# A change to a kernel

A Trainium2 kernel in Tile. Each change is traced through the code before it is run; then its result is given, and at the end why.

## The inputs

From the reference program:

~~~python
D_MODEL = 1024
BATCH = 1
SEQ = 512
DEPTH = 2
N_MEM = 256
EPS = 1e-6
MOBA_HEADS = 8
MOBA_HEAD_DIM = 64
MOBA_BLOCK = 256
MOBA_TOPK = 3
MOBA_Q_CHUNK = 64
A_WIDTH = MOBA_HEADS * MOBA_HEAD_DIM
POOL_WINDOWS = (2, 4, 8, 16)
POOL_GROUP = 128
POOL_WIDTH = POOL_GROUP * len(POOL_WINDOWS)
EV_IN = 3 * A_WIDTH + POOL_WIDTH
EV_MIX = A_WIDTH + POOL_WIDTH
SGU_GROUPS = 4
SGU_GROUP = 128
SGU_CHUNK = 128
SGU_WIDTH = SGU_GROUPS * SGU_GROUP
DN_HEADS = 4
DN_HEAD_DIM = 128
DN_WIDTH = DN_HEADS * DN_HEAD_DIM
DN_CONV = 4
DN_CHUNK = 64
OD_SPLITS = [2 * SGU_WIDTH, 2 * SGU_WIDTH + 3 * DN_WIDTH,
             2 * SGU_WIDTH + 4 * DN_WIDTH, 2 * SGU_WIDTH + 4 * DN_WIDTH + DN_HEADS]
OD_IN = 2 * SGU_WIDTH + 4 * DN_WIDTH + 2 * DN_HEADS
OD_MIX = SGU_WIDTH + DN_WIDTH
XATTN_HEADS = 4
XATTN_HEAD_DIM = D_MODEL // XATTN_HEADS
D_FF = 256 * ((8 * D_MODEL // 3 + 255) // 256)
FFN_CONV = 3
N_EVEN = (DEPTH + 1) // 2
N_ODD = DEPTH // 2
~~~

The reference program's inputs, by name, type and shape:

~~~text
x: float32 [1, 512, 1024]
mem: float32 [1, 256, 1024]
mem_norm: float32 [1024]
norm_mix: float32 [2, 1024]
norm_xattn: float32 [2, 1024]
norm_ffn: float32 [2, 1024]
ev_w_in: float32 [1, 1024, 2048]
pool_w: float32 [1, 4, 128, 128]
pool_scale: float32 [1, 512]
ev_w_out: float32 [1, 1024, 1024]
od_w_in: float32 [1, 1024, 3080]
sgu_ln_g: float32 [1, 512]
sgu_ln_b: float32 [1, 512]
sgu_w: float32 [1, 4, 128, 128]
sgu_b: float32 [1, 4, 128]
dn_conv: float32 [1, 4, 1536]
dn_a_log: float32 [1, 4]
dn_dt_bias: float32 [1, 4]
dn_norm_g: float32 [1, 128]
od_w_out: float32 [1, 1024, 1024]
xattn_wq: float32 [2, 1024, 1024]
xattn_wkv: float32 [2, 1024, 2048]
xattn_wo: float32 [2, 1024, 1024]
ffn_w_up: float32 [2, 1024, 5632]
ffn_conv: float32 [2, 3, 5632]
ffn_w_down: float32 [2, 2816, 1024]
final_norm: float32 [1024]
~~~

## The kernel

This version passes the check below. Parts that the changes do not touch are left out, as marked.

~~~python
from collections import deque
from contextlib import ExitStack
import concourse.bass as bass
import concourse.tile as tile
from concourse import mybir
F32 = mybir.dt.float32
F32R = mybir.dt.float32r
I32 = mybir.dt.int32
BF16 = mybir.dt.bfloat16
AF = mybir.ActivationFunctionType
ALU = mybir.AluOpType
AX = mybir.AxisListType.X
PSUM = bass.MemoryType.PSUM
P = 128
S = 512
D = 1024
KT = D // P
TT = S // P
M = 256
EPS = 1e-6
DFF = 2816
FT = DFF // P
SPLIT = 5
PB = 2
WB = 3, 3, 2
KB = 2
FILL_QT = 7
FILL_AV = 6
FILL_INV = 2.7
FILL_LEV = 1.5
FILL_SCAN = 2
THIRDS = ((0, 8), (8, 15), (15, 22))
POOL_WINDOWS = (2, 4, 8, 16)
def f32(ap):
    return ap.bitcast(F32)
class Kernel:
    def __init__(self, ctx, tc, ins, out, dumps=None):
        self.ctx, self.tc, self.nc = ctx, tc, tc.nc
        self.i, self.out, self.dumps = ins, out, dumps or {}
        pool = lambda name, bufs, **kw: ctx.enter_context(tc.tile_pool(name=name, bufs=bufs, **kw))
        self.const = pool("const", 1)
        self.hp = pool("hp", 1)
        self.xp = pool("xp", KT)
        self.wraw = pool("wraw", WB[0])
        self.wsp = pool("wsp", WB[1])
        self.wk = pool("wk", 2)
        self.small = pool("small", 2)
        self.uid = 0
        self.ps_mm = pool("ps_mm", 4, space=PSUM)
        self.ps_sc = pool("ps_sc", 2, space=PSUM)
        self.ps_pt = pool("ps_pt", 2, space=PSUM)
        self.kvp = pool("kvp", 1)
        self.queue = deque()
    def later(self, *gens):
        self.queue.extend(gens)
    def fill(self, amount):
        while amount > 0 and self.queue:
            done = next(self.queue[0], None)
            if done is None:
                self.queue.popleft()
            else:
                amount -= done
    def finish_gen(self, gen):
        while gen in self.queue:
            self.fill(1)
    def drain(self):
        while self.queue:
            self.fill(1)
    def n(self, s):
        self.uid += 1
        return f"{s}_{self.uid}"
    def mm(self):
        return self.ps_mm.tile([P, 512], F32, tag="mm", name=self.n("mm"))
    def sc(self):
        return self.ps_sc.tile([P, 512], F32, tag="sc", name=self.n("sc"))
    def pt(self):
        return self.ps_pt.tile([P, 512], F32, tag="pt", name=self.n("pt"))
    def tmp(self, shape=(P, S), tag="t", bufs=None, dt=F32, pool=None):
        return (pool or self.wk).tile(list(shape), dt, tag=tag, bufs=bufs, name=self.n(tag))
    def tiny(self, w, tag, bufs=2):
        return self.small.tile([P, w], F32, tag=tag, bufs=bufs, name=self.n(tag))
    def split(self, h, l, src, scale=None, sub=None):
        nc = self.nc
        if scale is None:
            nc.scalar.copy(h, src)
            (sub or nc.vector).tensor_sub(l, src, f32(h))
        else:
            nc.scalar.activation(h, src, AF.Copy, scale=scale)
            nc.vector.scalar_tensor_tensor(l, src, scale, f32(h), op0=ALU.mult, op1=ALU.subtract)
    def mm3(self, ps, lh, ll, rh, rl, start, stop):
        t = self.nc.tensor
        t.matmul(ps, lh, rh, start=start, stop=False)
        t.matmul(ps, lh, rl, start=False, stop=False)
        t.matmul(ps, ll, rh, start=False, stop=stop)
    def fetch(self, src):
        raw = self.wraw.tile([P, 1024], F32, tag="raw", name=self.n("wr"))
        self.nc.sync.dma_start(raw[:, :src.shape[-1]], src)
        return raw
    def wload(self, src, sub=None, raw=None, parts=1):
        nc = self.nc
        cols = src.shape[-1]
        raw = raw or self.fetch(src)
        h = self.wsp.tile([P, 1024], F32R, tag="wh", name=self.n("wh"))
        l = self.wsp.tile([P, 1024], F32R, tag="wl", bufs=WB[2], name=self.n("wl"))
        for c in range(0, cols, cols // parts):
            q = slice(c, c + cols // parts)
            nc.scalar.copy(h[:, q], raw[:, q])
        sub, w = (sub or nc.gpsimd), (M if sub is None else 2 * S)
        for c in range(0, cols, w):
            q = slice(c, min(c + w, cols))
            sub.tensor_sub(l[:, q], raw[:, q], f32(h[:, q]))
        return h, l
    def proj_low_last(self, src, xs):
        h, l = self.wload(src)
        ps, t, K = self.mm(), self.nc.tensor, len(xs)
        for k, (xh, xl) in enumerate(xs):
            c = slice(k * P, (k + 1) * P)
            t.matmul(ps, h[:, c], xh, start=k == 0, stop=False)
            t.matmul(ps, h[:, c], xl, start=False, stop=False)
        for k, (xh, _) in enumerate(xs):
            t.matmul(ps, l[:, k * P:(k + 1) * P], xh, start=False, stop=k == K - 1)
        return ps
    def proj(self, src, xs, n=S, sub=None, between={}):
        h, l = self.wload(src, sub)
        ps = self.mm()
        for k, (xh, xl) in enumerate(xs):
            if k in between:
                between[k]()
            c = slice(k * P, (k + 1) * P)
            self.mm3(ps[:, :n], h[:, c], l[:, c], xh, xl, k == 0, k == len(xs) - 1)
        return ps
    def proj_late(self, srcs, xs):
        ws = [(*self.wload(src), self.mm()) for src in srcs]
        K = len(xs)
        for ks in (range(K - 1), range(K - 1, K)):
            for h, l, ps in ws:
                for k in ks:
                    c = slice(k * P, (k + 1) * P)
                    self.mm3(ps, h[:, c], l[:, c], *xs[k], k == 0, k == K - 1)
        return [ps for _, _, ps in ws]
    def proj_gen(self, src, xs, done, n=S, sub=None):
        h, l = self.wload(src, sub)
        ps = self.mm()
        for k, (xh, xl) in enumerate(xs):
            c = slice(k * P, (k + 1) * P)
            self.mm3(ps[:, :n], h[:, c], l[:, c], xh, xl, k == 0, k == len(xs) - 1)
            if k == len(xs) - 1:
                done(ps)
            yield n / S
    def proj_tok_gen(self, srcs, xs, nt, done, sub=None):
        ps = [self.mm() for _ in range(nt)]
        for m, src in enumerate(srcs):
            h, l = self.wload(src, sub)
            for j in range(2):
                k = 2 * m + j
                xh, xl = xs[k]
                c = slice(j * 512, (j + 1) * 512)
                for t in range(nt):
                    q = slice(t * P, t * P + P)
                    self.mm3(ps[t], xh[:, q], xl[:, q], h[:, c], l[:, c], k == 0, k == KT - 1)
                    if k == KT - 1:
                        done(t, ps[t])
                    yield 1
    def proj_tok(self, srcs, xs, nt=TT, sub=None, raws=(), banks=None):
        ps = banks or [self.mm() for _ in range(nt)]
        for m, src in enumerate(srcs):
            h, l = self.wload(src, sub, *((raws[m], 2) if m < len(raws) else ()))
            for j in range(2):
                k = 2 * m + j
                xh, xl = xs[k]
                c = slice(j * 512, (j + 1) * 512)
                for t in range(nt):
                    q = slice(t * P, (t + 1) * P)
                    self.mm3(ps[t], xh[:, q], xl[:, q], h[:, c], l[:, c], k == 0, k == KT - 1)
        return ps
    def rsqrt(self, v, w, tag):
        nc = self.nc
        iv = self.small.tile([P, w], I32, tag="rsq_i", name=self.n("rsqi"))
        r = self.tiny(w, "rsq_r")
        nc.vector.tensor_scalar(iv, v.bitcast(I32), 1, None, op0=ALU.logical_shift_right)
        nc.vector.tensor_scalar(r.bitcast(I32), iv, -1, 0x5F3759DF, op0=ALU.mult, op1=ALU.add)
        for it in range(3):
            a = self.tiny(w, "rsq_a")
            nc.vector.tensor_mul(a, r, r)
            b = self.tiny(w, "rsq_b")
            nc.vector.scalar_tensor_tensor(b, v, -0.5, a, op0=ALU.mult, op1=ALU.mult)
            r2 = self.tiny(w, tag if it == 2 else "rsq_r")
            nc.vector.scalar_tensor_tensor(r2, b, 1.5, r, op0=ALU.add, op1=ALU.mult)
            r = r2
        return r
    def norm_begin(self, gain):
        self.g, self.acc, self.xs = gain, self.tmp(tag="acc", bufs=1), [None] * KT
    def norm_tile(self, k):
        nc = self.nc
        h = self.h[k]
        xh = self.xp.tile([P, S], F32R, tag="xh", name=self.n("xh"))
        xl = self.xp.tile([P, S], F32R, tag="xl", name=self.n("xl"))
        self.split(xh, xl, h, scale=self.g[:, k:k + 1])
        self.xs[k] = (xh, xl)
        self.sumsq(h, slice(0, S), k == 0)
    def sumsq(self, h, q, first):
        nc, acc = self.nc, self.acc[:, q]
        if first:
            nc.scalar.square(acc, h)
        else:
            sq = self.tmp(tag="sq")[:, q]
            nc.scalar.square(sq, h)
            nc.vector.tensor_add(acc, acc, sq)
    def norm_end(self, nt=TT, acc=None, more=None):
        nc, accs = self.nc, [acc or self.acc] + ([] if more is None else [more])
        ps = self.pt()
        for t in range(nt):
            for n, a in enumerate(accs):
                nc.tensor.matmul(ps[:, 2 * t:2 * t + 2], a[:, t * P:(t + 1) * P], self.ones2, start=n == 0,
                                 stop=n == len(accs) - 1)
        v = self.tiny(nt, "nv")
        nc.vector.tensor_scalar(v, ps[:, :2 * nt].rearrange("p (t o) -> p t o", o=2)[:, :, 0], 1.0 / D, EPS,
                                op0=ALU.mult, op1=ALU.add)
        return self.rsqrt(v, nt, "rstd")
    def norm_around(self, srcs, xs):
        got = {}
        def sums():
            got["r"] = self.norm_end()
        def row():
            got["rb"] = self.norm_row(got["r"])
        ps = self.proj(srcs[0], xs, between={KT - 1: sums}), self.proj(srcs[1], xs, between={6: row})
        return ps, got["r"], got["rb"]
    def norm_row(self, r):
        return self.row_bc(r, TT, self.tmp(tag="acc", bufs=1))
    def row_ps(self, r, nt):
        pb = self.pt()
        for t in range(nt):
            self.nc.tensor.transpose(pb[:, t * P:(t + 1) * P], r[:, t:t + 1].to_broadcast([P, P]), self.ident)
        return pb
    def row_bc(self, r, nt, out):
        pb = self.row_ps(r, nt)
        self.nc.scalar.copy(out[:, :nt * P], pb[:, :nt * P])
        return out
    def add_h(self, n, ps):
        self.nc.vector.tensor_add(self.h[n], self.h[n], ps)
    def act_tile(self):
        h = self.act.tile([P, S], F32R, tag="ah", name=self.n("ah"))
        l = self.act.tile([P, S], F32R, tag="al", name=self.n("al"))
        return h, l
    def dump(self, name):
        if name in self.dumps:
            for k in range(KT):
                self.nc.sync.dma_start(self.dumps[name][k * P:(k + 1) * P, :], self.h[k])
    def setup(self):
        nc, i, c = self.nc, self.i, self.const
        self.hall = self.hp.tile([P, KT, S], F32, name="h")
        self.h = [self.hall[:, k, :] for k in range(KT)]
        self.gains = c.tile([P, 8, KT], F32, name="gains")
        nc.scalar.dma_start(self.gains, i["gains"])
        self.first = []
        for k in range(KT):
            if k < 6:
                if k % 2 == 0:
                    self.first.append(self.wraw.tile([P, 1024], F32, tag="raw", name=self.n("wr")))
                q = slice(k % 2 * 512, k % 2 * 512 + 512)
                nc.sync.dma_start(self.first[-1][:, q], i["ev_wv"][k // 2][:, q])
            nc.sync.dma_start(self.h[k], i["xT"][k * P:(k + 1) * P, :])
        self.mem_r = c.tile([P, 2], F32, name="mem_r")
        self.kv_tiles(0)
        nc.gpsimd.memset(self.mem_k[:, :2], 0.0)
        ps = self.pt()
        for _ in range(2):
            nc.tensor.matmul(ps, self.mem_k[:, 0, :P], self.mem_k[:, :2].rearrange("p k m -> p (k m)"), start=True,
                             stop=True)
        warm = c.tile([P, 1], F32, name="warm")
        nc.gpsimd.memset(warm, 0.0)
        nc.scalar.activation(warm, warm, AF.Exp)
        self.ident_r = c.tile([P, P], F32R, name="ident")
        self.ident = f32(self.ident_r)
        nc.gpsimd.memset(self.ident, 1.0)
        nc.gpsimd.affine_select(out=self.ident_r, in_=self.ident, compare_op=ALU.is_equal, fill=0.0, base=0,
                                pattern=[[1, P]], channel_multiplier=-1)
        self.ones2 = c.tile([P, 2], F32, name="ones2")
        nc.gpsimd.memset(self.ones2, 1.0)
        self.pscale = c.tile([P, 4], F32, name="pscale")
        nc.scalar.dma_start(self.pscale, i["pool_scale"])
    def gain(self, j):
        return self.gains[:, j, :]
    def even(self):
        nc, tc, i = self.nc, self.tc, self.i
        with ExitStack() as st:
            self.act = st.enter_context(tc.tile_pool(name="act_e", bufs=KT))
            ep = st.enter_context(tc.tile_pool(name="ep", bufs=2))
            e1 = st.enter_context(tc.tile_pool(name="e1", bufs=1))
            mp = st.enter_context(tc.tile_pool(name="mem0", bufs=1))
            mask = e1.tile([P, S], BF16, name="mask")
            nc.gpsimd.memset(mask, 0.0)
            nc.gpsimd.affine_select(out=mask[:, 384:], in_=mask[:, 384:], compare_op=ALU.is_ge, fill=-1e30, base=0,
                                    pattern=[[-1, P]], channel_multiplier=1)
            icnt = e1.tile([P, 16], F32, name="icnt")
            for t in range(16):
                nc.gpsimd.memset(icnt[:, t:t + 1], 1.0 / (t + 1))
            self.norm_begin(self.gain(0))
            for k in range(KT):
                self.norm_tile(k)
            xs = self.xs
            st.enter_context(tc.manual_schedule(engines={mybir.EngineType.PE}))
            W = i["ev_w"]
            pv = self.proj_tok([i["ev_wv"][m] for m in range(4)], xs, raws=self.first,
                               banks=[self.sc(), self.sc(), self.mm(), self.mm()])
            self.mem_load(0)
            first, r, rb = self.norm_around((W[4], W[0]), xs)
            cq = self.tiny(TT, "cq", 1)
            ncq = self.tiny(TT, "ncq", 1)
            nc.vector.tensor_scalar(cq, r, 0.125, None, op0=ALU.mult)
            nc.vector.tensor_scalar(ncq, r, -0.125, None, op0=ALU.mult)
            vs = [None] * TT
            for t in (2, 3, 0, 1):
                vv = e1.tile([P, 4, 2, 2, 64], F32R, tag=f"vv{t}", name=f"vv{t}")
                v4 = pv[t].rearrange("p (r h d) -> p r h d", h=2, d=64)
                for hh in range(2):
                    self.split(vv[:, :, hh, hh], vv[:, :, hh, 1 - hh], v4[:, :, hh], scale=r[:, t:t + 1])
                vs[t] = vv
            b_out, poolw, pooled_t = [], {}, {}
            def pooled(g, w, ps):
                pf = self.tmp(tag="kf", bufs=3)
                nc.vector.tensor_mul(pf, ps, rb)
                cur, sh = pf, 1
                while sh < w:
                    nx = self.tmp(tag="sq")
                    nc.vector.tensor_copy(nx[:, :sh], cur[:, :sh])
                    nc.vector.tensor_add(nx[:, sh:], cur[:, sh:], cur[:, :S - sh])
                    cur, sh = nx, 2 * sh
                po = ep.tile([P, S], F32, tag="po", bufs=1, name=self.n("po"))
                nc.vector.scalar_tensor_tensor(po[:, w:], cur[:, w:], 1.0 / w, pf[:, w:], op0=ALU.mult,
                                               op1=ALU.subtract)
                nc.vector.tensor_mul(po[:, :w], cur[:, :w], icnt[:, :w])
                nc.vector.tensor_sub(po[:, :w], po[:, :w], pf[:, :w])
                pooled_t[g] = po
                poolw[g] = ep.tile([P, P], F32, tag="poolw", bufs=1, name=self.n("poolw"))
                nc.scalar.dma_start(poolw[g], i["pool_w"][:, g, :])
            def pool_tail(g):
                y = self.mm()
                nc.tensor.matmul(y, poolw[g], pooled_t[g], start=True, stop=True)
                bh, bl = self.act_tile()
                self.split(bh, bl, y, scale=self.pscale[:, g:g + 1])
                b_out.append((bh, bl))
                yield 1
            def pool_gen(g):
                return self.proj_gen(W[8 + g], xs, lambda ps: pooled(g, POOL_WINDOWS[g], ps))
            kq = {n: [None] * 4 for n in range(4)}
            def keys(pr, ps):
                kf = self.tmp(tag="kf", bufs=3)
                nc.vector.tensor_mul(kf, ps, rb)
                kh, kl = (ep.tile([P, S], F32R, tag=t, bufs=KB, name=self.n(t)) for t in ("kh", "kl"))
                self.split(kh, kl, kf)
                kq[pr][:2] = kh, kl
            def queries(pr, ps):
                qh, ql = (ep.tile([P, S], F32R, tag=t, bufs=KB, name=self.n(t)) for t in ("qh", "ql"))
                self.split(qh, ql, ps)
                kq[pr][2:] = qh, ql
            def kq_gens(pr):
                return [self.proj_gen(W[4 + pr], xs, lambda ps: keys(pr, ps)),
                        self.proj_gen(W[pr], xs, lambda ps: queries(pr, ps))]
            a_out = []
            def attend(pr):
                kh, kl, qh, ql = kq[pr]
                ah, al = self.act_tile()
                a_out.append((ah, al))
                rows = [slice(0, 64), slice(64, P)]
                pts = [(ep.tile([P, 3, S], F32R, tag="pth", bufs=PB, name=self.n("pth")),
                        ep.tile([P, 3, S], F32R, tag="ptl", bufs=PB, name=self.n("ptl"))) for _ in range(2)]
                def scores(qt):
                    nk = (qt + 1) * P
                    q = slice(qt * P, qt * P + P)
                    ss = [self.sc() for _ in range(2)]
                    for n, (x, y) in enumerate(((qh, kh), (qh, kl), (ql, kh))):
                        for s, w in zip(ss, rows):
                            nc.tensor.matmul(s[:, :nk], x[w, q], y[w, :nk], start=n == 0, stop=n == 2)
                    ps_ = []
                    for s in ss:
                        mx = self.tiny(1, "mx", 4)
                        nc.vector.tensor_tensor_reduce(out=s[:, :nk], in0=s[:, :nk], in1=mask[:, S - nk:], scale=1.0,
                                                       scalar=-3e38, op0=ALU.add, op1=ALU.max, accum_out=mx)
                        nb = self.tiny(1, "nb", 4)
                        nc.vector.tensor_scalar(nb, mx, ncq[:, qt:qt + 1], None, op0=ALU.mult)
                        p = self.tmp(tag="p", bufs=2, pool=ep)
                        sm = self.tiny(1, "sm", 4)
                        nc.scalar.activation(p[:, :nk], s[:, :nk], AF.Exp, bias=nb, scale=cq[:, qt:qt + 1],
                                             accum_out=sm)
                        rs = self.tiny(1, "rs", 4)
                        nc.vector.reciprocal(rs, sm)
                        nc.scalar.activation(p[:, :nk], p[:, :nk], AF.Copy, scale=rs)
                        ps_.append(p)
                    return ps_
                def turn(qt, ps_):
                    q = slice(qt * P, qt * P + P)
                    for p, (pth, ptl) in zip(ps_, pts):
                        t_ = self.pt()
                        for kt in range(qt + 1):
                            nc.tensor.transpose(t_[:, kt * P:(kt + 1) * P], p[:, kt * P:(kt + 1) * P], self.ident)
                        n = min(qt + 1, 3)
                        self.split(pth[:, :n, q], ptl[:, :n, q],
                                   t_[:, :n * P].rearrange("p (k q) -> p k q", q=P))
                        if qt == 3:
                            self.split(pth[:, 1, :P], ptl[:, 1, :P], t_[:, 3 * P:])
                for qt in range(TT):
                    ps_ = scores(qt)
                    self.fill(FILL_QT + (4 if (pr, qt) == (0, 3) else 0))
                    turn(qt, ps_)
                yield
                af = self.tmp(tag="kf", bufs=3)
                for hh, (w, (pth, ptl)) in enumerate(zip(rows, pts)):
                    o = self.mm()
                    for kt in range(TT):
                        a, b = (kt, slice(kt * P, S)) if kt < 3 else (1, slice(0, P))
                        v = vs[kt][:, pr, hh].rearrange("p j d -> p (j d)")
                        for j, pt in enumerate((pth, ptl)):
# ... lines 414 to 421 left out
            parts = self.mem_split(
                lambda k: (mp.tile([P, S], F32R, name=f"mh{k}"), mp.tile([P, S], F32R, name=f"ml{k}")))
            def step(gen):
                yield next(gen)
            def mem_part(kind, n):
                if not hasattr(self, "mem_gen"):
                    self.mem_gen = dict(zip("kv", self.mem_gens(0)))
                yield from self.mem_gen[kind][n]
            def mixed(gen, small, at):
                for n, u in enumerate(gen):
                    yield u
                    if n in at:
                        next(small)
            mk_ = [mem_part("k", n) for n in range(KT)]
            plan = [[step(rms)] + kq_gens(1)[1:] + [mixed(pool_gen(0), parts, (1, 4, 7)), mixed(mem_part("v", 0), parts, (2, 6))],
# ... lines 437 to 441 left out
            for pr in range(4):
                need = kq_gens(pr + 1) if 0 < pr < 3 else plan[0][1:2] if pr == 0 else []
                self.later(*need * (pr > 0), *plan[pr])
                steps = attend(pr)
# ... lines 446 to 452 left out
    def out_proj(self, W, xs, gain):
        self.norm_begin(gain)
        for n in range(KT):
            ps = self.proj(W[n], xs)
            self.add_h(n, ps)
            self.norm_tile(n)
    def mem_load(self, layer):
        if layer:
            self.kv_tiles(layer)
        self.nc.sync.dma_start(self.mem_x, self.i["memT"])
    def kv_tiles(self, layer):
        self.mem_k = self.kvp.tile([P, KT, M], F32, tag="mk", name=f"mk{layer}")
        self.mem_v = self.kvp.tile([P, 2, 2, 512], F32, tag="mv", name=f"mv{layer}")
        self.mem_x = self.mem_v.rearrange("p t h f -> p (t h f)").rearrange("p (k m) -> p k m", k=KT)
    def mem_rms(self):
        nc, mk = self.nc, self.mem_k
        for k in range(0, KT, 2):
            nc.scalar.square(mk[:, k:k + 2], self.mem_x[:, k:k + 2])
        w = KT // 2
        while w:
            nc.vector.tensor_add(mk[:, :w], mk[:, :w], mk[:, w:2 * w])
            w //= 2
        yield 0
        nc.vector.tensor_copy(self.mem_r, self.norm_end(2, acc=mk[:, 0]))
        yield 0
    def mem_split(self, new):
# ... lines 479 to 482 left out
        for k in range(0, KT, 2):
            for j in range(k, k + 2):
                mt = self.mem_x[:, j]
                nc.vector.scalar_tensor_tensor(mt, mt, self.gain(6)[:, j:j + 1], mem_b, op0=ALU.mult, op1=ALU.mult)
            mh, ml = new(k)
            self.split(mh, ml, self.mem_x[:, k:k + 2].rearrange("p k m -> p (k m)"))
            self.ms += [(mh[:, :M], ml[:, :M]), (mh[:, M:], ml[:, M:])]
            yield 0
    def mem_gens(self, layer, sub=None):
        nc, i, mk, mv, ms = self.nc, self.i, self.mem_k, self.mem_v, self.ms
        def key(n):
            return self.proj_gen(i["xk"][layer, n], ms, lambda ps: nc.scalar.copy(mk[:, n, :], ps[:, :M]), M, sub)
        def value(hf):
            return self.proj_tok_gen([i["xv"][layer, hf, m] for m in range(4)], ms, 2,
                                     lambda t, ps: nc.scalar.copy(mv[:, t, hf, :], ps), sub)
        return [key(n) for n in range(KT)], [value(hf) for hf in range(2)]
    def xattn(self, layer):
# ... lines 500 to 502 left out
        with ExitStack() as st:
            self.act = st.enter_context(tc.tile_pool(name=f"act_x{layer}", bufs=KT))
            kv = st.enter_context(tc.tile_pool(name=f"kv{layer}", bufs=1))
            ap = st.enter_context(tc.tile_pool(name=f"ap{layer}", bufs=2))
            o_out = []
            def queries(hd):
                qs = []
                for d in range(2):
                    ps = self.proj(wq[2 * hd + d], xs)
                    qh = ap.tile([P, S], F32R, tag=f"qh{d}", name=self.n("xqh"))
                    ql = ap.tile([P, S], F32R, tag=f"ql{d}", name=self.n("xql"))
                    self.split(qh, ql, ps)
                    qs.append((qh, ql))
                return qs
            first = queries(0)
            r = self.norm_end()
            c = self.tiny(TT, "xc", 1)
            ncq = self.tiny(TT, "xnc", 1)
            nc.vector.tensor_scalar(c, r, 1.0 / 16, None, op0=ALU.mult)
            nc.vector.tensor_scalar(ncq, r, -1.0 / 16, None, op0=ALU.mult)
            ks, vs = [], [[None] * 2 for _ in range(2)]
            for n in range(KT):
                kh = kv.tile([P, M], F32R, name=f"xkh{n}")
                kl = kv.tile([P, M], F32R, name=f"xkl{n}")
                self.split(kh, kl, self.mem_k[:, n, :])
                ks.append((kh, kl))
            for hf in range(2):
                for t in range(2):
                    vh = kv.tile([P, 512], F32R, name=f"xvh{hf}{t}")
                    vl = kv.tile([P, 512], F32R, name=f"xvl{hf}{t}")
# ... lines 533 to 536 left out
            for hd in range(4):
                qs, nxt = nxt, queries(hd + 1) if hd < 3 else None
                pp = [self.pt() for _ in range(2)]
                for t2 in range(2):
                    s = self.sc()
                    for u in range(2):
                        t = 2 * t2 + u
                        q = slice(t * P, t * P + P)
                        for d in range(2):
                            self.mm3(s[:, u * M:(u + 1) * M], qs[d][0][:, q], qs[d][1][:, q], *ks[2 * hd + d],
                                     d == 0, d == 1)
                    mx = self.tiny(2, "xmx")
                    nc.vector.reduce_max(mx, s.rearrange("p (u m) -> p u m", u=2), axis=AX)
                    nb = self.tiny(2, "xnb")
                    nc.vector.tensor_mul(nb, mx, ncq[:, 2 * t2:2 * t2 + 2])
                    sm = self.tiny(2, "xsm")
                    p = self.tmp(tag="xp", bufs=2, pool=ap)
                    for u in range(2):
                        t = 2 * t2 + u
                        nc.scalar.activation(p[:, u * M:(u + 1) * M], s[:, u * M:(u + 1) * M], AF.Exp,
                                             bias=nb[:, u:u + 1], scale=c[:, t:t + 1], accum_out=sm[:, u:u + 1])
                    rs = self.tiny(2, "xrs")
                    nc.vector.reciprocal(rs, sm)
                    for u in range(2):
                        t = 2 * t2 + u
                        nc.vector.tensor_scalar(p[:, u * M:(u + 1) * M], p[:, u * M:(u + 1) * M], rs[:, u:u + 1], None,
                                                op0=ALU.mult)
                        for m in range(2):
                            nc.tensor.transpose(pp[m][:, t * P:(t + 1) * P], p[:, u * M + m * P:u * M + (m + 1) * P],
                                                self.ident)
                ps_ = []
                for m in range(2):
                    ph = ap.tile([P, S], F32R, tag=f"xph{m}", name=self.n("xph"))
                    pl = ap.tile([P, S], F32R, tag=f"xpl{m}", name=self.n("xpl"))
# ... lines 571 to 582 left out
    def ffn(self, layer, gain):
# ... lines 584 to 586 left out
        with ExitStack() as st:
            self.act = st.enter_context(tc.tile_pool(name=f"act_f{layer}", bufs=KT))
            fp = st.enter_context(tc.tile_pool(name=f"fp{layer}", bufs=2))
            cw = fp.tile([P, 2 * FT, 3], F32, tag="cw", name=f"cw{layer}", bufs=1)
# ... lines 591 to 593 left out
            for th, (a, b) in enumerate(THIRDS):
                acts = []
                for j in range(a, b):
                    ys = []
                    for part in range(2):
                        ps = self.proj(up[j, part], xs) if j else first[part]
                        hf = fp.tile([P, S], F32, tag=f"hf{part}", name=self.n("hf"))
                        nc.vector.tensor_mul(hf, ps, rb)
# ... lines 602 to 604 left out
                        for tap in (1, 0):
                            sh = 2 - tap
                            nc.vector.scalar_tensor_tensor(y[:, sh:], hf[:, :S - sh], w[:, tap:tap + 1], y[:, sh:],
                                                           op0=ALU.mult, op1=ALU.add)
                        ys.append(y)
                    sg = fp.tile([P, S], F32, tag="sg", name=self.n("sg"))
# ... lines 611 to 624 left out
                for n in range(KT):
                    ps = head[n] if n < 2 else (self.proj_low_last if n == 2 else self.proj)(srcs[n], acts)
                    self.add_h(n, ps)
                    if last:
                        self.norm_tile(n)
                off += (b - a) * P
    def odd(self):
        nc, tc, i = self.nc, self.tc, self.i
        W = i["od_w"]
        xs = self.xs
        with ExitStack() as st:
            st.enter_context(tc.manual_schedule(engines={mybir.EngineType.PE, mybir.EngineType.Pool}))
            dn = st.enter_context(tc.tile_pool(name="dn", bufs=1))
            self.act = st.enter_context(tc.tile_pool(name="act_o", bufs=4))
            op = st.enter_context(tc.tile_pool(name="op", bufs=1))
            o2 = st.enter_context(tc.tile_pool(name="o2", bufs=2))
            b8 = st.enter_context(tc.tile_pool(name="b8", bufs=1))
            dp = st.enter_context(tc.tile_pool(name="dram", bufs=1, space=bass.MemoryType.DRAM))
            def big(name, tag=None, dt=F32, shape=(P, 4, 4, P)):
                return (dn if tag in ("A", "B") else b8).tile(list(shape), dt, tag=tag or name, name=name)
            lng = op.tile([P, 4], F32, name="lng")
            nc.scalar.dma_start(lng, i["ln_g"])
            sgw = op.tile([P, 4, P], F32, name="sgw")
            nc.scalar.dma_start(sgw, i["sgu_w"])
            sgb = op.tile([P, 4, P], F32, name="sgb")
            nc.scalar.dma_start(sgb.rearrange("p g t -> p (g t)"), i["sgu_b"].to_broadcast([P, 512]))
            dconv = op.tile([P, 12, 4], F32, name="dconv")
            nc.scalar.dma_start(dconv, i["dn_conv"])
            alog = op.tile([P, 4], F32, name="alog")
            nc.scalar.dma_start(alog, i["a_log"].to_broadcast([P, 4]))
            dtb = op.tile([P, 4], F32, name="dtb")
            nc.scalar.dma_start(dtb, i["dt_bias"].to_broadcast([P, 4]))
            ng = op.tile([P, 1], F32, name="ng")
            nc.scalar.dma_start(ng, i["dn_norm_g"])
            wba = op.tile([P, KT, 8], F32, name="wba")
            nc.scalar.dma_start(wba, i["w_ba"])
            ones = self.ones2[:, 0:1].to_broadcast([P, P])
            def tri(name, strict, upper, dt=F32):
                t = op.tile([P, P], dt, name=name)
                s = 1 if upper else -1
                nc.gpsimd.memset(f32(t), 1.0)
                nc.gpsimd.affine_select(out=t, in_=f32(t), compare_op=ALU.is_gt if strict else ALU.is_ge, fill=0.0,
                                        base=0, pattern=[[s, P]], channel_multiplier=-s)
                return t
            def conv_silu(tile_no, ps, out):
                hf = self.tmp(tag="kf", bufs=3)
                nc.vector.tensor_mul(hf, ps, rb)
                w = dconv[:, tile_no, :]
                y = self.pt()
                nc.scalar.activation(y, hf, AF.Copy, scale=w[:, 3:4])
                for tap in (2, 1, 0):
                    sh = 3 - tap
                    nc.vector.scalar_tensor_tensor(y[:, sh:], hf[:, :S - sh], w[:, tap:tap + 1], y[:, sh:],
                                                   op0=ALU.mult, op1=ALU.add)
                nc.scalar.activation(out, y, AF.Silu)
            t16 = lambda name, tag=None: op.tile([P, 4, 4], F32, tag=tag or name, name=name)
# ... lines 681 to 700 left out
            def key(hd):
                return self.proj_gen(W[4 + hd], xs,
                                     lambda ps: conv_silu(4 + hd, ps, kT[:, hd].rearrange("p c t -> p (c t)")))
            vts, qT = {}, big("qT")
            def value(hd):
                def done(ps):
                    vts[hd] = self.tmp(tag="kf", bufs=3)
                    conv_silu(8 + hd, ps, vts[hd])
                return self.proj_gen(W[8 + hd], xs, done)
            def value_turn(hd):
                pk = self.pt()
                for c in range(4):
                    nc.tensor.transpose(pk[:, c * P:(c + 1) * P], vts[hd][:, c * P:(c + 1) * P], self.ident)
                for c in range(4):
                    nc.scalar.activation(Dv[:, c, hd, :], pk[:, c * P:(c + 1) * P], AF.Copy, scale=rki[:, c, hd:hd + 1])
            def query(hd):
                return self.proj_gen(W[hd], xs, lambda ps: conv_silu(hd, ps, qT[:, hd].rearrange("p c t -> p (c t)")))
            def query_turn(hd):
                pk = self.pt()
                for c in range(4):
                    nc.tensor.transpose(pk[:, c * P:(c + 1) * P], qT[:, hd, c, :], self.ident)
                sq = self.tmp(tag="sq")
                nc.scalar.square(sq, pk)
                nc.vector.reduce_sum(nq[:, :, hd], sq.rearrange("p (c d) -> p c d", c=4), axis=AX)
            def query_key(hd):
                pk = self.sc()
                for c in range(4):
                    nc.tensor.matmul(pk[:, c * P:(c + 1) * P], kT[:, hd, c, :], qT[:, hd, c, :], start=True, stop=True)
                nc.vector.tensor_mul(E[:, :, hd, :], E[:, :, hd, :], ph4(pk))
            gn = big("gn")
            def gate():
                return self.proj_tok_gen(
                    [i["od_wg"][m] for m in range(4)], xs, TT,
                    lambda t, ps: nc.scalar.activation(gn[:, t].rearrange("p h d -> p (h d)"), ps, AF.Silu,
                                                       scale=r[:, t:t + 1]))
            got = {}
            parts = self.mem_split(lambda k: self.act_tile())
            def gate_parts():
                for n, u in enumerate(gate()):
                    yield u
                    if n in (11, 16, 21, 26, 31):
                        next(parts)
            def mem_part(kind, n):
                if not got:
                    next(parts, None)
                    got["k"], got["v"] = self.mem_gens(1)
                yield from got[kind][n]
# ... lines 748 to 763 left out
            def rows(gen, t):
                gen = parts_of.setdefault("v", gen)
                for _ in range(4):
                    u = next(gen, None)
                    if u is None:
                        return
                    yield u
# ... lines 771 to 781 left out
            bt = op.tile([P, 4, 8], F32, name="bt")
# ... lines 783 to 786 left out
            nc.scalar.activation(beta, bt[:, :, 0:4], AF.Exp, scale=-1.0)
            nc.vector.tensor_scalar(beta, beta, 1.0, None, op0=ALU.add)
            nc.vector.reciprocal(beta, beta)
            av, e_, u_, d_, l_, z_, g_ = (t16(x) for x in ("av", "e_", "u_", "d_", "l_", "z_", "g_"))
            ea = op.tile([P, 4], F32, name="ea")
# ... lines 792 to 794 left out
            nc.scalar.activation(e_, e_, AF.Exp, scale=-1.0)
            nc.vector.tensor_scalar(u_, e_, 1.0, None, op0=ALU.add)
            nc.vector.tensor_scalar(d_, u_, 1.0, None, op0=ALU.subtract)
            nc.scalar.activation(l_, u_, AF.Ln)
            nc.vector.tensor_scalar(z_, d_, 0.0, None, op0=ALU.is_equal)
            nc.vector.tensor_add(d_, d_, z_)
            nc.vector.reciprocal(d_, d_)
            nc.vector.tensor_mul(l_, l_, d_)
            nc.vector.tensor_add(l_, l_, z_)
            nc.vector.tensor_mul(l_, l_, e_)
            nc.vector.scalar_tensor_tensor(l_, av, 0.0, l_, op0=ALU.max, op1=ALU.add)
            nc.vector.scalar_tensor_tensor(g_, l_, -1.0, b4(ea), op0=ALU.mult, op1=ALU.mult)
            neg = op.tile([P, P], F32R, name="neg")
            nc.gpsimd.memset(f32(neg), 0.0)
# ... lines 809 to 814 left out
            eg = op.tile([P, 3, 4, 4], F32, name="eg")
            nc.scalar.activation(eg.rearrange("p a c h -> p (a c h)"), pg[:, :48], AF.Exp)
            negc = t16("negc")
            nc.vector.tensor_scalar(negc, eg[:, 0], -1.0, None, op0=ALU.mult)
            ghr = op.tile([P, 4, 4], F32R, name="ghr")
            glo = t16("glo", "av")
# ... lines 821 to 825 left out
            E = big("E")
# ... lines 827 to 830 left out
            def decays(c):
                Gh = o2.tile([P, 4, P], F32R, tag="a", name=self.n("Gh"), bufs=1)
                Gl = o2.tile([P, 4, P], F32R, tag="b", name=self.n("Gl"), bufs=1)
                nc.vector.tensor_mul(Gh, lb, f32(ghr)[:, c, :, None].to_broadcast([P, 4, P]))
                nc.vector.tensor_mul(Gl, lb, glo[:, c, :, None].to_broadcast([P, 4, P]))
                return Gh, Gl
            def decays_exp(c, Gh, Gl):
                pd = self.sc()
                nc.tensor.matmul(pd, gtr, Gh.rearrange("p h t -> p (h t)"), start=True, stop=False)
                nc.tensor.matmul(pd, gtr, Gl.rearrange("p h t -> p (h t)"), start=False, stop=False)
                nc.tensor.matmul(ph4(pd), self.ident_r, neg[:, None, :].to_broadcast([P, 4, P]), start=False, stop=True)
                nc.scalar.activation(E[:, c].rearrange("p h t -> p (h t)"), pd, AF.Exp)
            def keys_turn(c):
                pk = self.pt()
                for hd in range(4):
                    nc.tensor.transpose(pk[:, hd * P:(hd + 1) * P], kT[:, hd, c, :], self.ident)
                nc.scalar.copy(Kt[:, c].rearrange("p h d -> p (h d)"), pk)
                sq = self.tmp(tag="sq")
                nc.scalar.square(sq, pk)
                nc.vector.reduce_sum(nk[:, c, :], sq.rearrange("p (h d) -> p h d", h=4), axis=AX)
            for c in range(4):
                G = decays(c)
                self.fill(4)
                decays_exp(c, *G)
                if c < 2:
                    keys_turn(2 * c)
                    keys_turn(2 * c + 1)
            nc.vector.tensor_scalar(nk, nk, EPS, None, op0=ALU.add)
            rk = self.rsqrt(fl(nk), 16, "rk")
            cj = t16("cj")
# ... lines 861 to 864 left out
            da = dp.tile([4, 16, 32, 32], F32, name="da")
            db = dp.tile([2, 4, 16, 16, 32], F32, name="db")
# ... lines 867 to 883 left out
            L, U = lanes[:, 0], lanes[:, 1, :16]
# ... lines 885 to 912 left out
            m64 = op.tile([P, P], BF16, name="m64")
            m128 = op.tile([P, P], BF16, name="m128")
# ... lines 915 to 919 left out
            nc.gpsimd.tensor_mul(sgw, sgw, le[:, None, :].to_broadcast([P, 4, P]))
            nc.vector.tensor_scalar(nq, nq, EPS, None, op0=ALU.add)
            rq = self.rsqrt(fl(nq), 16, "rq")
            qa = t16("qa")
            qa2 = t16("qa2")
            nc.vector.tensor_scalar(fl(qa), rq, P ** -0.5, None, op0=ALU.mult)
            nc.vector.tensor_scalar(fl(qa2), rq, P ** -0.5, None, op0=ALU.mult)
            nc.vector.scalar_tensor_tensor(qa2, qa2, 1.0 / P, qa, op0=ALU.mult, op1=ALU.mult)
            self.fill(16)
            zt = big("zt", "C", F32, (P, 4, 512))
            vns = [zt[:, t, :] for t in range(TT)]
            mv = op.tile([P, 4, 2], F32, name="mv")
            def gelu_stats(t, ps):
                nc.scalar.activation(vns[t], ps, AF.Gelu_apprx_tanh, scale=r[:, t:t + 1])
                bs = self.tiny(6, "bs")
                nc.vector.bn_stats(bs, vns[t])
                nc.vector.bn_aggr(mv[:, t, :], bs)
            def spatial():
                yield from self.proj_tok_gen([i["od_wz"][m] for m in range(4)], xs, TT, gelu_stats)
                vv = self.tiny(4, "vv")
                nc.vector.tensor_scalar(vv, mv[:, :, 1], EPS, None, op0=ALU.add)
                rv = self.rsqrt(vv, 4, "rv")
                for t in range(TT):
                    zv = vns[t]
                    nc.vector.tensor_scalar(zv, zv, mv[:, t, 0:1], rv[:, t:t + 1], op0=ALU.subtract, op1=ALU.mult)
            self.later(spatial(), mem_part("v", 1))
            Tb = big("Tb", "B")
            for c in range(4):
                nc.vector.transpose(Tb[:, c].rearrange("p h t -> p (h t)"), Ub[:, c].rearrange("p h t -> p (h t)"))
            def level_y(m_, c):
                py = self.sc()
                for hd in range(4):
                    nc.tensor.matmul(py[:, hd * P:(hd + 1) * P], Bh[:, c, hd, :], Tb[:, c, hd, :], start=True,
                                     stop=True)
                Y = o2.tile([P, 4, P], F32, tag="d", name=self.n("Y"))
                nc.vector.tensor_mul(Y, ph4(py), m_[:, None, :].to_broadcast([P, 4, P]))
                return Y
# ... lines 957 to 981 left out
            for c in range(4):
                if St is not None:
# ... lines 984 to 987 left out
                    for hd in range(4):
                        nc.vector.scalar_tensor_tensor(Dv[:, c, hd, :], pk[:, hd * P:(hd + 1) * P], negc[:, c, hd:hd + 1],
                                                       Dv[:, c, hd, :], op0=ALU.mult, op1=ALU.add)
                    p1 = self.sc()
                    for hd in range(4):
# ... lines 993 to 995 left out
                X = Dv[:, c]
# ... lines 997 to 999 left out
                vt = o2.tile([P, 4, P], F32, tag="a", name=self.n("vt"), bufs=1)
                nc.vector.tensor_mul(vt, ph4(pv), cj[:, c, :, None].to_broadcast([P, 4, P]))
                self.fill(FILL_SCAN)
                if c < 3:
# ... lines 1004 to 1007 left out
                    Sn = o2.tile([P, 4, P], F32, tag="d", name=self.n("S"))
                    if St is None:
                        nc.vector.tensor_copy(Sn, ph4(pS))
                    else:
                        for hd in range(4):
                            nc.vector.scalar_tensor_tensor(Sn[:, hd, :], St[:, hd, :], eg[:, 2, c, hd:hd + 1],
                                                           pS[:, hd * P:(hd + 1) * P], op0=ALU.mult, op1=ALU.add)
                qk, o = E[:, c], Dv[:, c]
                po = self.pt()
                for hd in range(4):
                    nc.tensor.matmul(po[:, hd * P:(hd + 1) * P], qk[:, hd, :], vt[:, hd, :], start=True, stop=True)
                if St is not None:
                    nc.vector.tensor_mul(o, ph4(p1), eg[:, 0, c, :, None].to_broadcast([P, 4, P]))
                    nc.vector.tensor_add(o, o, ph4(po))
                else:
                    nc.scalar.copy(o, ph4(po))
                sq = self.tmp(tag="sq")
# ... lines 1025 to 1029 left out
            nc.vector.tensor_mul(ms, ms, qa2)
            nc.vector.tensor_scalar(ms, ms, EPS, None, op0=ALU.add)
            f = self.rsqrt(fl(ms), 16, "of")
            nc.vector.tensor_mul(f, f, fl(qa))
            dh = big("dh", "A", F32R, (P, 4, S))
            dl = big("dl", "B", F32R, (P, 4, S))
            for c in range(4):
                o = Dv[:, c]
                for hd in range(4):
                    nc.vector.scalar_tensor_tensor(o[:, hd, :], o[:, hd, :], f[:, 4 * c + hd:4 * c + hd + 1],
                                                   gn[:, c, hd, :], op0=ALU.mult, op1=ALU.mult)
            def out_turn(c):
                pd = self.pt()
                for hd in range(4):
                    nc.tensor.transpose(pd[:, hd * P:(hd + 1) * P], Dv[:, c, hd, :], self.ident)
                cs = slice(c * P, (c + 1) * P)
                self.split(dh[:, :, cs], dl[:, :, cs], ph4(pd), scale=ng)
# ... lines 1047 to 1050 left out
            def units_of(g):
                ps = self.proj(W[12 + g], xs)
                uf = self.tmp(tag="kf", bufs=3)
                nc.vector.tensor_mul(uf, ps, rb)
                nc.scalar.activation(uf, uf, AF.Gelu_apprx_tanh)
                return uf
            def gated(g, uf):
# ... lines 1058 to 1062 left out
                nc.vector.scalar_tensor_tensor(cf.rearrange("p (t s) -> p t s", t=4),
                                               sp.rearrange("p (t s) -> p t s", t=4), lng[:, g:g + 1],
                                               sgb[:, g:g + 1, :].to_broadcast([P, 4, P]), op0=ALU.mult, op1=ALU.add)
                nc.vector.tensor_mul(cf, cf, uf)
                ch, cl = self.act_tile()
# ... lines 1068 to 1084 left out
    def finish(self, down, off, acts):
# ... lines 1086 to 1090 left out
        def product(n, q, between={}):
            w, sq = q.stop - q.start, None
            if n < 3:
                ps = head[n] if n < 2 else self.proj_low_last(down[n][:, off:], acts)
            elif w == S:
                ps = self.proj(down[n][:, off:], acts)
            else:
                ps = self.mm()
                wh, wl = last[n - SPLIT]
# ... lines 1100 to 1106 left out
            if n == KT - 1:
                sq = self.tmp(tag="sq")
                nc.scalar.square(sq[:, :w], h)
            else:
                self.sumsq(h, q, n == 0)
            nc.scalar.activation(h, h, AF.Copy, scale=g[:, n:n + 1])
            return sq
        def scale_out(q, pb):
            rb = self.tmp(tag="kf", bufs=3)
            nc.scalar.copy(rb[:, :M], pb[:, :M])
            for n in (6, 0, 2, 4):
                h = self.hall[:, n:n + 2, q]
                (nc.gpsimd if n == 6 else nc.vector).tensor_mul(
                    h, h, (rb if n == 6 else pb)[:, None, :M].to_broadcast([P, 2, M]))
                (nc.sync if n % 4 else nc.scalar).dma_start(
                    self.out[n * P:(n + 2) * P, q].rearrange("(k p) t -> p k t", p=P), h)
        with self.tc.tile_pool(name="last", bufs=1) as lp:
            for n in range(SPLIT):
                product(n, slice(0, S))
            for n in range(SPLIT, KT):
                raw = self.fetch(down[n][:, off:])
                wh, wl = (lp.tile([P, K * P], F32R, name=f"{x}{n}") for x in ("lastwh", "lastwl"))
# ... lines 1129 to 1132 left out
            def sums():
                got["r"] = self.norm_end(2, acc=self.acc[:, qs[0]], more=sq)
            def row():
                got["pb"] = self.row_ps(got["r"], 2)
# ... lines 1137 to 1155 left out
def _tiles(w):
    k, n = w.shape
    return w.reshape(k // P, P, n // P, P).transpose(2, 1, 0, 3).reshape(n // P, P, k)
def _moving(w):
    return w.reshape(4, 2, P, 512).transpose(0, 2, 1, 3).reshape(4, P, 1024)
def _cols(v):
    return v.reshape(-1, P).T
# ... lines 1163 to 1186 left out
def kernel(**inputs):
# ... lines 1188 to 1192 left out
    ins = {k: nc.dram_tensor(f"in_{k}", v.shape, mybir.dt.from_np(v.dtype), kind="ExternalInput").ap()
           for k, v in arrays.items()}
    out = nc.dram_tensor("out_T", (D, S), F32, kind="ExternalOutput").ap()
# ... lines 1196 to 1200 left out
~~~

## The check

Each version is built for the chip and then run in the instruction-level simulator with its race detector on. The run must end, and the outputs must be finite and agree with the reference within bounds. A version can fail by a data race, a semaphore race, a deadlock, NaN or inf, wrong values, a read of memory that it has not written, or a refusal by the build. The simulator fills memory that was never written with NaN and refuses most reads of bytes that still belong to an earlier tile. Tile gives a tile its slot at its first write; tiles of one tag take their slots in the order in which the code first writes them, while other ready work may be reordered; a deadlock over slots is found when the kernel is built.

## Change 1, to the kernel above

~~~diff
--- before.py
+++ after.py
@@ -24,6 +24,8 @@
 PB = 2
 WB = 3, 3, 2
 KB = 2
+ROOT = 0x1FBB4F2E - 2 * 2 ** 23
+HERON = 2.95e-4
 FILL_QT = 7
 FILL_AV = 6
 FILL_INV = 2.7
@@ -175,18 +177,14 @@
         return ps
     def rsqrt(self, v, w, tag):
         nc = self.nc
-        iv = self.small.tile([P, w], I32, tag="rsq_i", name=self.n("rsqi"))
-        r = self.tiny(w, "rsq_r")
-        nc.vector.tensor_scalar(iv, v.bitcast(I32), 1, None, op0=ALU.logical_shift_right)
-        nc.vector.tensor_scalar(r.bitcast(I32), iv, -1, 0x5F3759DF, op0=ALU.mult, op1=ALU.add)
-        for it in range(3):
-            a = self.tiny(w, "rsq_a")
-            nc.vector.tensor_mul(a, r, r)
-            b = self.tiny(w, "rsq_b")
-            nc.vector.scalar_tensor_tensor(b, v, -0.5, a, op0=ALU.mult, op1=ALU.mult)
-            r2 = self.tiny(w, tag if it == 2 else "rsq_r")
-            nc.vector.scalar_tensor_tensor(r2, b, 1.5, r, op0=ALU.add, op1=ALU.mult)
-            r = r2
+        s, q, e, u = (self.tiny(w, t) for t in ("rsq_s", "rsq_q", "rsq_e", "rsq_u"))
+        nc.vector.tensor_scalar(s.bitcast(I32), v.bitcast(I32), 0.5, ROOT, op0=ALU.mult, op1=ALU.add)
+        nc.vector.tensor_mul(q, v, s)
+        nc.vector.scalar_tensor_tensor(e, q, ((1 - HERON) / 4) ** 2, s, op0=ALU.mult, op1=ALU.add)
+        nc.vector.tensor_mul(u, v, e)
+        nc.vector.scalar_tensor_tensor(u, u, 0.25, e, op0=ALU.mult, op1=ALU.add)
+        r = self.tiny(w, tag)
+        nc.vector.reciprocal(r, u)
         return r
     def norm_begin(self, gain):
         self.g, self.acc, self.xs = gain, self.tmp(tag="acc", bufs=1), [None] * KT
~~~

### Trace

1. The diff, hunk by hunk.
 - Hunk 1 adds `ROOT = 0x1FBB4F2E - 2 * 2 ** 23` and `HERON = 2.95e-4`, two Python numbers.
 - Hunk 2 replaces the body of `rsqrt`. Tags `rsq_i`, `rsq_r`, `rsq_a` and `rsq_b` go. Tags `rsq_s`, `rsq_q`, `rsq_e` and `rsq_u` come, all `[P, w]` F32 in `self.small`, two slots each. The result keeps the caller's `tag`. Five VectorE instructions and a `reciprocal` replace the seed and three Newton steps. PSUM, DMA and explicit semaphores are untouched.

2. Space. The old body held four scratch tags of two slots, one of them I32; the new one holds four of two, all F32 of the same widths. Widths are 2, 4 and 16 in the visible calls (`norm_end(2, ...)`, `norm_end()`, `fl(nk), 16`, `vv, 4`). The pool does not grow in any way that matters.

3. Slots and ordering. Can the four scratch tiles deadlock or be read before a write? First writes run s, q, e, u, r. `s` is written through `s.bitcast(I32)`, the same bytes later read as F32 by `tensor_mul(q, v, s)`. `q` is written there and read by the next line, `e` is written there and read by the two after it, and `u` is written by `tensor_mul(u, v, e)` before its in-place update. `r` is written by `reciprocal(r, u)`. No tile in the body needs a second slot of its own tag, so one call never waits on itself. On a third call `s` reuses the first call's slot, whose last reader is that call's `e` instruction, already earlier in the code. All are Tile-tracked, so the same-engine read-after-write waits, which the Trainium skill's Vector engine page says are needed, are generated. This closes.

4. In-place update `scalar_tensor_tensor(u, u, 0.25, e, ...)`. Input and output are the same elements at the same addresses, not a shifted overlap, so each element is read before its own result lands. Both tensor inputs are full 128-partition SBUF tiles starting at partition 0, so no differing start quadrants arise. This closes.

5. Operand legality of the seed. `tensor_scalar(s.bitcast(I32), v.bitcast(I32), 0.5, ROOT, mult, add)` takes an int32 tensor in and out with fp32 immediates. The removed line did `mult` by -1 and `add` of 0x5F3759DF on int32, the same arithmetic form. The Vector engine page gives fp32 internal compute with integer operands converted, so 0.5 is a meaningful factor; the result is rounded to 24 bits, which costs tens of units in a mantissa of 2^23. That is a relative error around 1e-5 at most in a seed, harmless there.

6. Value of the seed. ROOT = 532369198 - 16777216 = 515591982. For v = 1.0 the bits are 1065353216; half is 532676608; the sum is 1048268590, which is about 0x3E7B4F2E. The exponent field is 124 (2^-3) with mantissa about 1.963, so s is about 0.245. For v = 4.0 the bits grow by 2^24, half adds 2^23, and s is about 0.49. So s is about sqrt(v)/4, with the usual few per cent seed error. The two exponent steps taken off ROOT are exactly that division by 4.

7. What do the following lines make of it? The name HERON suggests Heron's iteration for a square root, which needs v divided by the estimate. With a quotient, q = v/s = 4 sqrt(v), times about 1/16 plus s gives sqrt(v)/2; then v/e = 2 sqrt(v), times 0.25 plus e gives sqrt(v). The constants fit that form exactly. The question is whether the code forms quotients.

8. The code: `nc.vector.tensor_mul(q, v, s)` forms q = v * s, and `nc.vector.tensor_mul(u, v, e)` forms v * e. Both are products. Nowhere before the final line is there a reciprocal or a divide. So e = s * (1 + 0.0625 v) approximately, and u = e * (1 + 0.25 v), hence u is about sqrt(v)/4 * (1 + v/16) * (1 + v/4).

9. Numbers by hand. For v = 1: s = 0.245, q = 0.245, e = 0.245 * 0.06246 + 0.245 = 0.2607, then u = 0.2607 * 0.25 + 0.2607 = 0.3259, and r = 3.07. The wanted value is 1. For v = 4: s = 0.49, q = 1.96, e = 0.613, u = 1.226, r = 0.816 against 0.5. For v = 0.01: both brackets are near 1, u is about 0.025, and r is about 40 against 10. For v = 30: sqrt is 5.48, u is about 1.37 * 2.88 * 8.5 = 33.5, and r is 0.030 against 0.183. The result matches only near v = 7, where the brackets multiply to about 4.

10. Does some consumer cancel the factor? `norm_end` returns r as `rstd`; `cq = 0.125 * r` scales the scores in the softmax, `split(vv..., scale=r[:, t:t + 1])` scales the values, and `pf = ps * rb` scales the pooled input. The values leave attention linearly in r, and no later line in `pooled` or `pool_tail` renormalises before the residual `add_h`. In the odd layer `rk` and `rq` should make unit keys and queries; a wrong factor in `rk` enters the recurrence. Every norm is off, by a factor that varies with v, so no constant cancels it.

11. Could NaN or inf come first? v has EPS added in the visible uses, so u is positive and `reciprocal` stays finite; r for v = 1e-6 is about 4000. In the softmaxes the bias is -scale * max from the same r, so exponents stay at or below zero. The beta path uses `Exp(scale=-1.0)` then `1 +` and `reciprocal`, which needs an input near -88 to overflow. The delta-rule state could grow if keys come out longer than unit, since for small `nk` the factor nears 4, but for `nk` above about 7 they shrink. That growth is possible, not shown, and depends on inputs and partly omitted lines.

12. Weighing. Slots, ordering and operand forms close. The certain fault, on every schedule and at the first norm, is that products stand where quotients are needed: r is about 3 for a unit mean square. The forecast is finite but wrong outputs; overflow in the odd layer's recurrence is the distant second.

Verdict before the run: it gives wrong values (chance of passing: 2 in 100).

### Result

The version produced NaN or inf.

~~~text
NonfiniteError: dt.float32@Dv_6768_set+1024:[[2048, 128], [1, 512]]_acted has 27391 nonfinite elements, 41.79534912109375%
~~~

## Trying a fix

Step 8 found the fault: `q` and `u` are products where Heron needs quotients. The 27391 nonfinite elements, 41.795 percent of 65536, are reported as `_acted` for chunk 2 of `Dv` (offset 1024, 512 wide), likely through step 11's recurrence growth. Repair: divide through `reciprocal` in both lines.

~~~diff
--- before.py
+++ after.py
@@ -180,7 +180,9 @@
         s, q, e, u = (self.tiny(w, t) for t in ("rsq_s", "rsq_q", "rsq_e", "rsq_u"))
         nc.vector.tensor_scalar(s.bitcast(I32), v.bitcast(I32), 0.5, ROOT, op0=ALU.mult, op1=ALU.add)
-        nc.vector.tensor_mul(q, v, s)
+        nc.vector.reciprocal(q, s)
+        nc.vector.tensor_mul(q, v, q)
         nc.vector.scalar_tensor_tensor(e, q, ((1 - HERON) / 4) ** 2, s, op0=ALU.mult, op1=ALU.add)
-        nc.vector.tensor_mul(u, v, e)
+        nc.vector.reciprocal(u, e)
+        nc.vector.tensor_mul(u, v, u)
         nc.vector.scalar_tensor_tensor(u, u, 0.25, e, op0=ALU.mult, op1=ALU.add)
         r = self.tiny(w, tag)
~~~

With quotients, a seed error near 3.5 percent becomes about 3e-4 after the first step, centred by `HERON`, and about 5e-8 after the second. The final `reciprocal` then gives the inverse root. No tile is added, and the in-place products use identical addresses. The remaining risk is the seed's fractional multiply on an int32 view; a rounding there costs little, but a different reading of 0.5 would spoil the seed. Chance of passing: 91 in 100.

The patched version passed the check.

The pass confirms that turning both products into quotients through `reciprocal` removes the fault; the patched version was not run on a chip. It does not show which instruction overflowed: the recurrence route was a likelihood resting partly on left-out lines. The patch cures the arithmetic and keeps the change's seed, `ROOT` and `HERON`. It gives up only the shorter body: eight VectorE instructions in place of six. The two edits were not tested apart.

## Why change 1 failed

A Heron step for a square root averages an estimate with v divided by that estimate, and a product cannot stand in for the quotient. The rule is arithmetic, read from the code. Before the change the Newton steps for the inverse root needed only products, so `tensor_mul` was right there. A chip executing the same products would return wrong norms too, whether or not a later value overflows.

The trace in hindsight. The wrong turn is step 12's ranking, "finite but wrong outputs", after step 11 had left the growth at "possible, not shown". Step 11 stopped at the key length, "the factor nears 4", without squaring it and compounding it over tokens. The square, near 16, can enter the recurrence once per token over a 512-token sequence, and the printed scan carries `Sn` from chunk to chunk with `scalar_tensor_tensor(Sn[:, hd, :], St[:, hd, :], ...)`. The boundary "for `nk` above about 7" marks only unit length; with beta near 1 and little decay, a delta-rule step can grow the state along the key once |k|² passes 2, which is `nk` below about 4.7. That would have made overflow a leading forecast rather than "the distant second", though the size of `nk` remains unknown. The lines that apply `rk` to the keys are left out, so the square is taken from the delta rule and not read from the code. The deciding steps 7 to 9 hold.

To carry over. When a change to a normalisation leaves its factor wrong, carry that factor through any recurrence it feeds, to the power with which it enters each step and compounded over the sequence, before forecasting finite values. In a Heron square root, check that the code forms v/s as a quotient, by a divide or by a product with a reciprocal.
